# A change to a kernel

A Trainium2 kernel in Tile. Each change is traced through the code before it is run; then its result is given, and at the end why.

## The inputs

From the reference program:

~~~python
D_MODEL = 1024
BATCH = 1
SEQ = 256
DEPTH = 2
N_HEADS = 16
HEAD_DIM = D_MODEL // N_HEADS
D_FF = 4 * D_MODEL
N_A_LAYERS = DEPTH // 2
N_B_LAYERS = DEPTH - N_A_LAYERS
MOBA_BLOCK = 256
MOBA_TOPK = 3
MOBA_Q_CHUNK = 16
FOX_Q_BLOCK = 128
RMS_EPS = 1e-6
NEG_INF = -1e30
DEPTH_2 = 1
EXPAND = 2
D_MIX = EXPAND * D_MODEL
D_SSD = D_MIX // 2
D_MLA = D_MIX - D_SSD
SSD_HEAD_DIM = 64
SSD_HEADS = D_SSD // SSD_HEAD_DIM
SSD_GROUPS = 2
SSD_HPG = SSD_HEADS // SSD_GROUPS
SSD_STATE = 128
CONV_WIDTH = 4
CHUNK = 128
MLA_HEADS = 8
QK_NOPE = 64
QK_ROPE = 32
QK_DIM = QK_NOPE + QK_ROPE
V_HEAD = D_MLA // MLA_HEADS
Q_LORA = 384
KV_LORA = 256
ROPE_THETA = 10000.0
Q_BLOCK = 128
D_FF_2 = 2816
N_MOD = 9
EPS = 1e-6
D_CONV = D_SSD + 2 * SSD_GROUPS * SSD_STATE
IN_WIDTHS = (D_SSD, D_SSD, SSD_GROUPS * SSD_STATE, SSD_GROUPS * SSD_STATE,
             SSD_HEADS, Q_LORA, KV_LORA, QK_ROPE)
D_IN_PROJ = sum(IN_WIDTHS)
IN_SPLITS = tuple(int(v) for v in np.cumsum(IN_WIDTHS)[:-1])
def setup_inputs(seed=0):
    out = dict(first_inputs(seed))
    for name, value in second_inputs(seed + 1).items():
        if name != "x":
            out[name + "_2"] = value
    return out
def setup_inputs(seed=0):
    import zlib
    import numpy as np
    out = dict(_drawn_inputs(seed))
    spreads = {}
    factors = {'attn_norm': 8.0,
     'kv_norm': 8.0,
     'mlp_norm': 3.275,
     'final_norm': 2.708,
     'conv_b_2': 7.442,
     'd_skip_2': 7.442,
     'ssd_norm_w_2': 3.302,
     'q_norm_w_2': 8.0,
     'kv_norm_w_2': 3.142,
     'mla_norm_w_2': 3.257,
     'norm_ffn2_2': 3.438}
    for name, (base, spread) in spreads.items():
        noise = np.random.default_rng([zlib.crc32(name.encode()), seed]).standard_normal(out[name].shape)
        drawn = base * np.exp(spread * noise) if base else spread * noise
        out[name] = __import__('jax').numpy.asarray(drawn.astype(out[name].dtype))
    for name, factor in factors.items():
        out[name] = (out[name] * factor).astype(out[name].dtype)
    return out
~~~

## The kernel

This version passes the check below. Parts that the changes do not touch are left out, as marked.

~~~python
import math
from contextlib import ExitStack
import concourse.bass as bass
import concourse.tile as tile
from concourse import mybir
from concourse._compat import with_exitstack
from concourse.bass_isa import ReduceOp
F32 = mybir.dt.float32
F32R = mybir.dt.float32r
I32 = mybir.dt.int32
AF = mybir.ActivationFunctionType
OP = mybir.AluOpType
AX = mybir.AxisListType
S = 256
D = 1024
H = 16
NEG = -1e30
EPS = 1e-6
TP = 128
F2 = 2816
D_CONV = 1536
INV_FREQ = [10000.0 ** (-i / 16.0) for i in range(16)]
@with_exitstack
def kernel_body(ctx: ExitStack, tc: tile.TileContext, a: dict, out: bass.AP):
    nc = tc.nc
    PE, ACT, DVE, POOL = nc.tensor, nc.scalar, nc.vector, nc.gpsimd
    def pool(name, bufs, **kw):
        return ctx.enter_context(tc.tile_pool(name=name, bufs=bufs, **kw))
    WB, RB = 5, 5
    const = pool("const", 1)
    rawp = pool("rawp", RB)
    whp = pool("whp", WB)
    res = pool("res", 1)
    b4 = pool("b4", 5)
    s2 = pool("s2", 3)
    adap = pool("adap", 2)
    tiny = pool("tiny", 18)
    trp = pool("trp", 4)
    cbp = pool("cbp", 3)
    dram = pool("dram", 1, space=bass.MemoryType.DRAM)
    psa = pool("psa", 4, space=bass.MemoryType.PSUM)
    psm = pool("psm", 4, space=bass.MemoryType.PSUM)
    ctx.enter_context(tc.manual_schedule())
    def acc_ps(shape=(TP, 512)):
        return psa.tile(list(shape), F32, tag="acc", name="acc")
    def mm_ps(shape=(TP, 512)):
        return psm.tile(list(shape), F32, tag="mm", name="mm")
    BUFS = {"x": 4, "q": 12, "m": 10, "ra": 3, "rb": 6, "pr": 3, "pT": 4, "gm": 3, "rr": 1}
    def sb(tag, shape=(TP, 512), dt=F32, name=None):
        return s2.tile(list(shape), dt, tag=tag, name=name or tag, bufs=BUFS[tag])
    def big(shape=(TP, D), name="b", dt=F32):
        return b4.tile(list(shape), dt, tag="b", name=name)
    def tt(shape, name="t", dt=F32):
        return tiny.tile(list(shape), dt, tag="t", name=name)
    def f(ap):
        return ap.bitcast(F32)
    def tok(t):
        return slice(t * TP, (t + 1) * TP)
    def cols(s):
        return slice(s * 512, (s + 1) * 512)
    sides = []
    def start(gen):
        s = [gen, 1]
        sides.append(s)
        return s
    def advance(s):
        try:
            s[1] = next(s[0]) or 1
        except StopIteration:
            sides.remove(s)
    def tick():
        for s in list(sides):
            s[1] -= 1
            if s[1] <= 0:
                advance(s)
    def finish(*some):
        while any(s in sides for s in some):
            for s in some:
                if s in sides:
                    advance(s)
    def after_all(*some):
        while any(s in sides for s in some):
            yield 1
    plan = []
    ready = {}
    at = {"dma": 0, "prep": 0, "live": 0}
# ... lines 87 to 104 left out
    def load_ahead(most=RB):
        while at["dma"] < min(len(plan), at["prep"] + most):
            e = plan[at["dma"]]
            if e[0] is None:
                j, half, kk = e[1:]
                raw = rawp.tile([TP, 2, 512], F32, tag="raw", name="raw")
                src = a["w_ada_2"][0, kk * 256:(kk + 1) * 256, j * D + half * 512:j * D + half * 512 + 512]
            else:
                w, r, m, c0, n = e[:5]
                raw = rawp.tile([TP, m, n], F32, tag="raw", name="raw")
# ... lines 115 to 123 left out
    def prepare():
        i = at["prep"]
        raw, e = ready.pop(i), plan[i]
# ... lines 127 to 131 left out
        if e[6]:
            ready[i] = []
            for k in range(m):
                hi, lo = pair("q", (TP, n))
                ACT.copy(hi, raw[:, k])
                DVE.tensor_tensor(lo, raw[:, k], f(hi), op=OP.subtract)
                ready[i].append((hi, lo))
# ... lines 139 to 141 left out
        else:
            hi = whp.tile([TP, m, n], F32R, tag="wh", name="wh")
            lo = whp.tile([TP, m, n], F32R, tag="wl", name="wl")
        if gain is None:
            ACT.copy(hi, raw)
            (POOL if i in on_pool else DVE).tensor_tensor(lo, raw, f(hi), op=OP.subtract)
        else:
# ... lines 149 to 169 left out
    def done(i):
        ready.pop(i)
        if not (plan[i][6] or plan[i][7]):
            at["live"] -= 1
    def by_t(xT, t):
        return [(x[0][:, j, tok(t)], x[1][:, j, tok(t)]) for x in xT for j in range(4)]
    def part(p, xs, ws, first, last):
        for n, ((xh, xl), (wh, wl)) in enumerate(zip(xs, ws)):
            PE.matmul(p, lhsT=xh, rhs=wh, start=first and n == 0, stop=False)
            PE.matmul(p, lhsT=xh, rhs=wl, start=False, stop=False)
            PE.matmul(p, lhsT=xl, rhs=wh, start=False, stop=last and n == len(ws) - 1)
    def by_token(idx, xs, ps, first=True, last=True, token_first=False, after=None, before=None):
        at_k = [sum(plan[i][2] for i in idx[:n]) for n in range(len(idx))]
        order = [(n, t) for t in range(2) for n in range(len(idx))] if token_first else \
            [(n, t) for n in range(len(idx)) for t in range(2)]
        for n, t in order:
# ... lines 186 to 190 left out
            if t == 1:
                done(idx[n])
            if after is not None and n == len(idx) - 1:
                after(t)
            tick()
    def by_feature(idx, xT, ps, before=None):
# ... lines 197 to 213 left out
    def pair(tag, shape=(TP, 512)):
        return sb(tag, shape, F32R, tag + "h"), sb(tag, shape, F32R, tag + "l")
    def split(hi, lo, src):
        ACT.copy(hi, src)
        DVE.tensor_tensor(lo, src, f(hi), op=OP.subtract)
    def transposed_into(hi, lo, blocks):
        p = mm_ps((TP, len(blocks), TP))
        for j, b in enumerate(blocks):
            PE.transpose(p[:, j, :], b, ident)
        split(hi, lo, p)
    def blocks(x, n=4):
        return [x[:, k * TP:(k + 1) * TP] for k in range(n)]
    def transposed(bl, tag):
        hi, lo = pair(tag, (TP, len(bl), TP))
        transposed_into(hi, lo, bl)
        return [(hi[:, j, :], lo[:, j, :]) for j in range(len(bl))]
    def new_xT():
        return [pair("x", (TP, 4, S)) for _ in range(2)]
    def into_xT(xT, t, s, bl):
        if not xT:
            xT += new_xT()
        hi, lo = xT[s]
        transposed_into(hi[:, :, tok(t)], lo[:, :, tok(t)], bl)
    def hidden_part(q):
        hi, lo = pair("m", (TP, 2, S))
        split(hi, lo, q)
        return [(hi[:, j, :], lo[:, j, :]) for j in range(2)]
    def by_block(hT):
        return lambda t: [(x[:, tok(t)], y[:, tok(t)]) for x, y in hT]
    def square_sum(ss, i, x, n):
        junk = sb("ra", name="junk")
        ACT.activation(out=junk[:, 0:x.shape[1]], in_=x, func=AF.Square, scale=n ** -0.5, accum_out=ss[:, i:i + 1])
    def mean_square(parts, n, eps=EPS):
        ss = tt((TP, 2), "ss")
        for i, x in enumerate(parts):
            square_sum(ss, i, x, n)
        return total(ss, len(parts), eps)
    def total(ss, n, eps):
        v = tt((TP, 1), "v")
        if n == 2:
            POOL.tensor_scalar(v, ss[:, 0:1], ss[:, 1:2], eps, op0=OP.add, op1=OP.add)
        else:
            POOL.tensor_scalar(v, ss[:, 0:1], eps, None, op0=OP.add)
        return v
    def rsqrt(v):
        y = tt((TP, 1), "y")
        POOL.tensor_tensor(y, v, minus_half, op=OP.pow)
        return y
    def warm(func):
        ACT.activation(out=tt((TP, 1), "warm"), in_=minus_half, func=func)
    def halves(x):
        return [x[:, 0:512], x[:, 512:1024]]
    def row_bc(src, n, dst, queue=None):
        (queue or nc.gpsimd).dma_start(dst, src.unsqueeze(0).to_broadcast([TP, n]))
        return dst
# ... lines 269 to 282 left out
    ident = const.tile([TP, TP], F32)
    POOL.memset(ident, 0.0)
    POOL.affine_select(out=ident, in_=ident, pattern=[[-1, TP]], compare_op=OP.not_equal,
                       fill=1.0, base=0, channel_multiplier=1)
    minus_half = const.tile([TP, 1], F32)
    POOL.memset(minus_half, -0.5)
    h = [res.tile([TP, D], F32, name=f"h{t}") for t in range(2)]
    def columns(n, parts, queue):
        rows = sb("ra", (TP, TP), name="rows")
        r = 0
        for src in parts:
            m = src.shape[0]
            queue.dma_start(rows[r:r + m, :], src)
            r += m
        c = const.tile([TP, n], F32, name=f"cols{n}")
        p = mm_ps((TP, n))
        PE.transpose(p, rows[0:n, :], ident[0:n, 0:n])
        DVE.tensor_copy(c, p)
        return c
    def col_list(c, i, n):
        return [c[:, i + k:i + k + 1] for k in range(n)]
    def keep_warm(n):
        p = mm_ps((TP, TP))
        for _ in range(n):
            PE.transpose(p, ident, ident)
# ... lines 308 to 311 left out
    cols1 = const.tile([TP, 24], F32)
    cols2 = const.tile([TP, 89], F32)
    g_mlp = [col_list(cols1, 0, 8), col_list(cols1, 8, 8)]
    g_kv = col_list(cols1, 16, 8)
    def plan_attention(qkv, w_o):
        ids = {}
        for g in range(2):
            for n in ((2, 0, 1) if g == 0 else (0, 1, 2)):
                w, c0, gain = qkv[n]
                ids["qkv"[n], g] = slab(w, 0, 8, c0 + g * 512, 512, gain)
        for g in range(2):
            for s in range(2):
                ids["o", g, s] = slab(w_o, g * 512, 4, s * 512, 512)
        return ids
    def first_slabs(w, c0, n):
        return slab(w, 0, 6, c0, n, m=2, early=3)
    def plan_hidden(ups, w_down, cuts, rate, after=0, ahead=None, following=None):
        up, down = [], []
        for j in range(len(cuts) + 1):
# ... lines 331 to 344 left out
    MLP_CUTS = [(j * 512, 512) for j in range(8)]
    FFN_CUTS = [(0, 512), (2560, 256)] + [(j * 512, 512) for j in range(1, 5)]
# ... lines 347 to 356 left out
    X = {"dt": first["X"] + slab(w_in, 6 * TP, 2, 2560, 400), "ckv": slab(w_in, 0, 8, 2960, 288, m=2),
# ... lines 358 to 379 left out
    ones = const.tile([TP, TP], F32)
    POOL.memset(ones, 1.0)
    upper = const.tile([TP, TP], F32)
    POOL.affine_select(out=upper, in_=ones, pattern=[[1, TP]], compare_op=OP.is_ge,
                       fill=0.0, base=0, channel_multiplier=-1)
    after = const.tile([TP, TP], F32)
    POOL.affine_select(out=after, in_=ones, pattern=[[-1, TP]], compare_op=OP.is_gt,
                       fill=0.0, base=0, channel_multiplier=1)
    dist = const.tile([TP, S], F32)
    POOL.iota(dist, pattern=[[-1, S]], base=TP, channel_multiplier=1, allow_small_or_imprecise_dtypes=True)
    POOL.affine_select(out=dist, in_=dist, pattern=[[-1, S]], compare_op=OP.is_ge, fill=1e32,
                       base=TP, channel_multiplier=1)
    mask = const.tile([TP, S], F32)
    POOL.memset(mask, 0.0)
    POOL.affine_select(out=mask, in_=mask, pattern=[[-1, S]], compare_op=OP.is_ge, fill=NEG,
                       base=TP, channel_multiplier=1)
    ada = {}
    def ada_begin(n):
        acc = adap.tile([TP, 512], F32, tag="ada", name="ada")
        for q in range(2):
            i = 2 * n + q
            ACT.mul(acc[:, q * 256:(q + 1) * 256], b_ada, ident[:, i:i + 1])
        return acc
    def ada_step(raw, j, half, kk):
        n = 2 * j + half
        if kk == 0:
            if half == 0:
                ada[j] = dram.tile([1, D], F32, name=f"mod{j}")
# ... lines 408 to 422 left out
    def modulation(j):
        m = big(name="mod")
        nc.sync.dma_start(m, ada[j].to_broadcast([TP, D]))
        def gain():
            for s in range(2):
                g = row_bc(norm2[j // 3][cols(s)], 512, sb("rb", name="gn"), nc.sync)
                yield 6
                DVE.scalar_tensor_tensor(out=m[:, cols(s)], in0=m[:, cols(s)], scalar=1.0, in1=g,
                                         op0=OP.add, op1=OP.mult)
        if j % 3 == 1:
            start(gain())
        return m
    BY_HALF = (0, 0), (1, 0), (0, 1), (1, 1)
    PACE = [(3, 1, 3, 3, 8), (2, 1, 2, 4, 1), (3, 2, 3, 6, 2)]
    def attention(halves_, scores, biased, values, put, ready_v=lambda: True, pace=None, give=None):
        sc, pT = {}, {}
        spacing, waits = pace[0], pace[1:]
# ... lines 440 to 443 left out
            pr = sb("pr", (TP, nh, (t + 1) * TP))
# ... lines 445 to 460 left out
            o = sb("pT", (TP, nh * (t + 1), TP))
# ... lines 462 to 472 left out
        def weigh(i, o_T, rs):
            t, nh = halves_[i][:2]
            vs = values(i)
            o = mm_ps((TP, nh, vs[0][0].shape[1]))
            for j in range(nh):
                for kb in range(t + 1):
                    PE.matmul(o[:, j, :], lhsT=o_T[:, j * (t + 1) + kb, :], rhs=vs[j][kb], start=kb == 0, stop=kb == t)
            put(i, o, rs)
# ... lines 481 to 499 left out
    HALVES = [(0, 4, 0, 0), (0, 4, 0, 1), (1, 2, 0, 0), (1, 2, 0, 1), (1, 2, 4, 0), (1, 2, 4, 1)]
    def heads_attention(g, q, k, v, bias, mixT):
        mix = [None, None]
        def head(i, j):
            return HALVES[i][2] + HALVES[i][3] + 2 * j
        def scores(i):
# ... lines 506 to 517 left out
            return {i: got[0], i + 1: got[1]}
        def biased(i, pr, sc):
            t, nh = HALVES[i][:2]
            if bias is None:
# ... lines 522 to 528 left out
            for j in range(nh):
                hd = 8 * g + head(i, j)
                DVE.scalar_tensor_tensor(out=pr[:, j, :], in0=sc[:, j, :], scalar=bias["query"][:, t, hd:hd + 1], in1=mk,
                                         op0=OP.add, op1=OP.add)
        def give(i, pT):
            t, nh, h0, _ = HALVES[i]
            o = mm_ps((TP, nh, TP))
# ... lines 536 to 547 left out
        def run():
            yield 3
            yield from attention(HALVES, scores, biased, None, None, lambda: len(v) == 2, PACE[g], give)
# ... lines 551 to 553 left out
        def before(t, k):
            finish(chains[t][k // 4])
# ... lines 556 to 563 left out
                y = sb("ra", (TP, TP), name="rstdb")
# ... lines 565 to 570 left out
            r = sb("rr", (TP, S), name="rrow")
# ... lines 572 to 578 left out
            def before0(t, k):
                if g == 0:
                    before(t, k)
                    if t == 1 and second:
                        second.pop()()
                    if t == 1 and k == 4:
                        rt.append(start(roots(ps, v)))
                        if layer == 1:
                            start_bias()
            by_token(ids["v", g], lambda t: by_t(xT, t), ps, before=before0,
                     after=lambda t: g and evacuate(t, ps, v))
        def evacuate(t, ps, v):
            o = sb("q", name="vtok")
            ACT.mul(o, ps[t], rstd[t])
            v.append(o)
        def queries(n, g, before=()):
            ps = [acc_ps((TP, 2, S)) for _ in range(2)]
            by_feature(ids[n, g], xT, ps)
            finish(*before)
            got = []
            for p in ps:
                o = sb("q", (TP, 2, S), name=n + "T")
                DVE.scalar_tensor_tensor(out=o, in0=p, scalar=0.125 if n == "q" else 1.0,
                                         in1=rrow[0].unsqueeze(1).to_broadcast([TP, 2, S]), op0=OP.mult, op1=OP.mult)
                got.append(o)
            return got
# ... lines 605 to 609 left out
        def start_bias():
            fb.append(start(forget_bias(xT, rstd, bias)))
# ... lines 612 to 623 left out
        def last_mix(t):
            while len(mixT[1][t]) < 4:
                advance(chain1)
            return mixT[1][t]
        def update(t, s):
            DVE.tensor_tensor(h[t][:, cols(s)], acc[t][s], h[t][:, cols(s)], op=OP.add)
            next_chain(t, s)
        token_first([ids["o", 1, s] for s in range(2)], last_mix, acc, False, update, BY_HALF)
    def one_tile(ids, xs, acc, s):
        def products(t):
            n = 0
            for i in ids:
                ws = take(i)
                part(acc[t][s], xs(t)[n:n + len(ws)], ws, False, False)
                n += len(ws)
                if t == 1:
                    done(i)
                tick()
        products(0)
        return lambda: products(1)
# ... lines 644 to 685 left out
        def square(t, s):
            yield 2
            square_sum(ss[t], s, h[t][:, cols(s)], D)
            if s == 1:
                vs[t].append(total(ss[t], 2, EPS))
        def go(t, s):
            chains[t][s] = start(chain(t, s))
        return chains, go
    def residual_chain(first=False):
        xT, vs = [], [[], []]
        chains, go = raw_chain(xT, [None, None], vs, first)
        return xT, vs, chains, go
# ... lines 698 to 724 left out
            def before(k):
                if j == 0:
                    finish(chains[0][k // 4], chains[1][k // 4])
# ... lines 728 to 734 left out
                r = sb("ra", (TP, 2, S), name="relu")
                ACT.activation(out=r, in_=p, func=AF.Relu)
                q = sb("rb", (TP, 2, S), name="sq")
# ... lines 738 to 740 left out
        def update(t, s, p):
            DVE.scalar_tensor_tensor(out=h[t][:, cols(s)], in0=p, scalar=r2[t], in1=h[t][:, cols(s)],
                                     op0=OP.mult, op1=OP.add)
            next_chain(t, s)
        hidden(plans, MLP_CUTS, up, update, order)
    def forget_bias(xT, rstd, bias):
# ... lines 747 to 753 left out
        fT = sb("ra", (H, S), name="fT")
# ... lines 755 to 770 left out
        lfn = sb("ra", (TP, 2, TP), name="lfn")
# ... lines 772 to 776 left out
        pT = mm_ps((TP, S))
        for t in range(2):
            PE.matmul(p[:, t, :], lhsT=upper, rhs=lf[:, t, :], start=True, stop=t == 0)
            PE.matmul(pT[:, tok(t)], lhsT=lfn[:, t, :], rhs=upper, start=True, stop=t == 0)
            if t == 1:
                PE.matmul(p[:, t, :], lhsT=ones, rhs=lf[:, 0, :], start=False, stop=True)
                PE.matmul(pT[:, tok(t)], lhsT=lfn[:, 0, :], rhs=ones, start=False, stop=True)
        bias["query"] = c = const.tile([TP, 2, H], F32, name="c")
        ACT.copy(c, p)
        bias["key"] = k = const.tile([TP, S], F32R, name="ck")
        ACT.copy(k, pT)
        for i in (32, 96):
            DVE.tensor_tensor(k[i:i + 32], pT[i:i + 32], f(k[i:i + 32]), op=OP.subtract)
    const_tiles = {n: const.tile([TP, H], F32, name=n) for n in ("bf_bc", "dtb_bc", "a_bc", "ds_bc")}
    bf_bc, dtb_bc, a_bc, ds_bc = const_tiles.values()
    c_act = const.tile([TP, 8], F32)
    b_ada = const.tile([TP, 256], F32)
    sin = const.tile([TP, 2, 16], F32)
    cos = const.tile([TP, 2, 16], F32)
    wf = [const.tile([TP, 8, H], F32R, name=n) for n in ("wfh", "wfl")]
    def fill_columns(c, parts):
        rows = sb("rb", (TP, TP), name="rows")
        r = 0
        for src in parts:
            m = src.shape[0]
            nc.gpsimd.dma_start(rows[r:r + m, :], src)
            r += m
        yield 12
        p = mm_ps((TP, r))
        PE.transpose(p, rows[0:r, :], ident[0:r, 0:r])
        DVE.tensor_copy(c, p)
    head_of = []
    def heads_of():
        e = tt((TP, H), "e")
        POOL.tensor_tensor(e, ident[:, 0:H], ident[:, 32:32 + H], op=OP.add)
        for i in (64, 96):
            POOL.tensor_tensor(e, e, ident[:, i:i + H], op=OP.add)
        for g in range(2):
            x = big((TP, 8, TP), "of", F32R)
            POOL.tensor_copy(x, e[:, 8 * g:8 * g + 8].unsqueeze(2).to_broadcast([TP, 8, TP]))
            head_of.append(x)
    def setup():
        yield 8
        yield from fill_columns(cols1, [a["mlp_norm"].rearrange("l (k p) -> (l k) p", p=TP),
                                        a["kv_norm"].rearrange("(k p) -> k p", p=TP)])
        raw = sb("rb", (TP, 8, H), name="wf")
        nc.gpsimd.dma_start(raw, a["w_f"].rearrange("(k p) f -> p k f", p=TP))
        for n, t in (("b_f", bf_bc), ("dt_bias_2", dtb_bc), ("a_log_2", a_bc), ("d_skip_2", ds_bc)):
            row_bc(a[n] if n == "b_f" else a[n][0], H, t)
        POOL.tensor_tensor(raw, raw, cols1[:, 16:24].unsqueeze(2).to_broadcast([TP, 8, H]), op=OP.mult)
        POOL.tensor_copy(wf[0], raw)
        POOL.tensor_tensor(wf[1], raw, f(wf[0]), op=OP.subtract)
    def setup2():
# ... lines 830 to 844 left out
        turns = tt((TP, 2, 16), "turns")
        DVE.tensor_tensor(ang, pos.unsqueeze(2).to_broadcast([TP, 2, 16]),
                          freq.unsqueeze(1).to_broadcast([TP, 2, 16]), op=OP.mult)
        DVE.tensor_scalar(turns, ang, 1.0 / (2 * math.pi), 12582912.0, op0=OP.mult, op1=OP.add)
        DVE.tensor_scalar(turns, turns, 12582912.0, None, op0=OP.subtract)
# ... lines 850 to 860 left out
    def modulated(xT, t, src, ys, r, shift):
        for s in range(2):
            DVE.scalar_tensor_tensor(out=ys[s], in0=src[s], scalar=r, in1=shift[:, cols(s)], op0=OP.mult, op1=OP.add)
        yield 8 if t else 4
        into_xT(xT, t, 0, blocks(ys[0]))
        yield 1
        into_xT(xT, t, 1, blocks(ys[1]))
    def add_gated(acc, t, c, gate):
        y = sb("ra", (TP, c.stop - c.start), name="gated")
        DVE.tensor_tensor(y, acc, gate[:, c], op=OP.mult)
        DVE.tensor_tensor(h[t][:, c], h[t][:, c], y, op=OP.add)
    def norm_chain(shift, gain):
        xT, ss, ys, chains = [], [None, None], [[], []], [None, None]
        def part(t, s):
            if s == 0:
                ss[t] = tt((TP, 2), "ss")
            square_sum(ss[t], s, h[t][:, cols(s)], D)
            y = sb("rb", name="hn")
            DVE.tensor_tensor(y, h[t][:, cols(s)], gain[:, cols(s)], op=OP.mult)
            ys[t].append(y)
            if s == 1:
                yield 1
                r = rsqrt(total(ss[t], 2, EPS))
                yield from modulated(xT, t, ys[t], ys[t], r, shift)
        def go(t, s):
            chains[t] = start(part(t, s))
        return xT, chains, go
    def two_norms_chain(fin, shift, gain):
        xT, ss, su, u, chains = [], [None, None], [None, None], [[], []], [None, None]
        def part(t, s):
            if s == 0:
                ss[t], su[t] = tt((TP, 2), "ss"), tt((TP, 2), "su")
            y = sb("rb", name="u")
            DVE.tensor_tensor(y, h[t][:, cols(s)], fin[:, cols(s)], op=OP.mult)
            square_sum(ss[t], s, h[t][:, cols(s)], D)
# ... lines 896 to 898 left out
            if s == 1:
# ... lines 900 to 903 left out
                DVE.scalar_tensor_tensor(out=w, in0=v, scalar=EPS, in1=w, op0=OP.mult, op1=OP.add)
                rr, r = rsqrt(w), rsqrt(v)
                yield from modulated(xT, t, halves(h[t]), [sb("rb", name="hn") for _ in range(2)], rr, shift)
                start(residual(t, r))
        def residual(t, r):
            yield 1
            for s in range(2):
                DVE.tensor_scalar(h[t][:, cols(s)], u[t][s], r, None, op0=OP.mult)
        def go(t, s):
            chains[t] = start(part(t, s))
        return xT, chains, go
    def ready_tokens(chains):
        def before(t, k):
            finish(chains[t])
            if t == 1:
                hold.clear()
        return before
    def ffn(plans, xT, chains, gate, next_chain, between, tail=None):
        pending = []
        def first_up(ids):
            parts = [pair("m", (TP, 2, S)) for _ in range(2)]
            sg = []
            def gates(t):
                x = sb("ra", name="sg")
                ACT.activation(out=x, in_=ps[t], func=AF.Silu)
                sg.append(x)
            def chain(t, q):
                yield 4
                for i, (hi, lo) in enumerate(parts):
                    transposed_into(hi[:, :, tok(t)], lo[:, :, tok(t)], blocks(q)[2 * i:2 * i + 2])
            def products(t):
                q = sb("rb", name="gu")
                DVE.tensor_tensor(q, sg[t], ps[t], op=OP.mult)
                pending.append(start(chain(t, q)))
            ps = [mm_ps() for _ in range(2)]
            by_token(ids[0], lambda t: by_t(xT, t), ps, token_first=True,
                     before=ready_tokens(chains), after=gates)
            ps = [mm_ps() for _ in range(2)]
            by_token(ids[1], lambda t: by_t(xT, t), ps, token_first=True, after=products)
            return [(hi[:, j, :], lo[:, j, :]) for hi, lo in parts for j in range(2)]
        def up(j, ids):
# ... lines 945 to 951 left out
            for p in ps:
                x = sb("ra", (TP, 2, S), name="sg")
                ACT.activation(out=x, in_=p, func=AF.Silu)
                sg.append(x)
            if j == len(FFN_CUTS) - 1:
                warm(AF.Exp)
            ps = [mm_ps((TP, 2, S)) for _ in range(n // S)]
            by_feature(ids[1], xT, ps)
            finish(*pending)
            hT = []
            for x, p in zip(sg, ps):
                q = sb("rb", (TP, 2, S), name="gu")
                DVE.tensor_tensor(q, x, p, op=OP.mult)
                hT += hidden_part(q)
            return hT
        def update(t, s, p):
            add_gated(p, t, cols(s), gate() if callable(gate) else gate)
            next_chain(t, s)
        hidden(plans, FFN_CUTS, up, update, None, tail)
    def rope(dst, src, t, n):
        c, s = (x[:, t, :].unsqueeze(1).to_broadcast([TP, n, 16]) for x in (cos, sin))
        u1, u2 = src[:, :, 0:16], src[:, :, 16:32]
        m = [trp.tile([TP, n, 16], F32, tag="tr", name="tr") for _ in range(4)]
        for o, u, w in ((m[0], u1, c), (m[1], u2, s), (m[2], u2, c), (m[3], u1, s)):
            DVE.tensor_tensor(o, u, w, op=OP.mult)
        DVE.tensor_tensor(dst[:, :, 0:16], m[0], m[1], op=OP.subtract)
        DVE.tensor_tensor(dst[:, :, 16:32], m[2], m[3], op=OP.add)
    def head_T(x, name):
        p = mm_ps((TP, 4, TP))
        for i in range(4):
            PE.transpose(p[0:96, i, :], x[:, i, :], ident)
        o = sb("q", (TP, 4, TP), name=name)
        ACT.copy(o[0:96], p[0:96])
        return o
    def mixer(xT, chains, gate, next_chain, between):
        kern = [col_list(cols2, w * 12, 12) for w in range(4)]
        kbias = col_list(cols2, 48, 12)
        dtr = keep.tile([TP, 2, H], F32, name="dtr")
        dt = keep.tile([TP, 2, H], F32, name="dt")
        dA = keep.tile([TP, 2, H], F32, name="dA")
        decay = keep.tile([TP, H], F32, name="decay")
        ea = keep.tile([TP, H], F32, name="ea")
        kr = [keep.tile([TP, 32], F32, name=f"kr{t}") for t in range(2)]
        cqT, ckT, rq, rk = [[], []], [[], []], [None, None], [None, None]
        latent = []
        def steps():
            e = tt((TP, 2, H), "dte")
            DVE.scalar_tensor_tensor(out=e, in0=dtr, scalar=-1.0, in1=dtr, op0=OP.mult, op1=OP.min)
            ACT.activation(out=e, in_=e, func=AF.Exp)
            yield 4
            l1 = log1p_of(e, (TP, 2, H))
            DVE.scalar_tensor_tensor(out=dt, in0=dtr, scalar=0.0, in1=l1, op0=OP.max, op1=OP.add)
            DVE.scalar_tensor_tensor(out=dA, in0=dt, scalar=-1.0, in1=a_bc.unsqueeze(1).to_broadcast([TP, 2, H]),
                                     op0=OP.mult, op1=OP.mult)
            yield 8
            p = mm_ps((TP, 2, H))
            PE.matmul(p[:, 0, :], lhsT=after, rhs=dA[:, 0, :], start=True, stop=True)
            PE.matmul(p[:, 1, :], lhsT=upper, rhs=dA[:, 1, :], start=True, stop=True)
            ACT.activation(out=decay, in_=p[:, 0, :], func=AF.Exp)
            ACT.activation(out=ea, in_=p[:, 1, :], func=AF.Exp)
        def latent_chain(x, n, dst, r, t, eps_n):
            ss = tt((TP, 2), "ss")
            square_sum(ss, 0, x[:, 0:eps_n], eps_n)
            yield 4
            v = tt((TP, 1), "v")
            POOL.tensor_scalar(v, ss[:, 0:1], EPS, 96.0 if r is rq else 1.0, op0=OP.add, op1=OP.mult)
            r[t] = rsqrt(v)
            dst[t] += transposed(blocks(x, n), "m")
        def queries(t):
            DVE.tensor_tensor(dtr[:, t, :], ps1[t][:, 0:H], dtb_bc, op=OP.add)
            x = sb("rb", (TP, 384), name="cq")
            ACT.copy(x, ps1[t][:, H:400])
            latent.append(start(latent_chain(x, 3, cqT, rq, t, 384)))
            if t == 1:
                latent.append(start(steps()))
        def keys(t):
            x = sb("rb", (TP, 288), name="ckv")
            ACT.copy(x, ps2[t])
            latent.append(start(latent_chain(x, 2, ckT, rk, t, 256)))
            rope(kr[t].unsqueeze(1), x[:, 256:288].unsqueeze(1), t, 1)
        xs = lambda t: by_t(xT, t)
        ps1 = [acc_ps((TP, 400)) for _ in range(2)]
        by_token(X["dt"], xs, ps1, token_first=True, before=ready_tokens(chains), after=queries)
        ps2 = [acc_ps((TP, 288)) for _ in range(2)]
        by_token(X["ckv"], xs, ps2, after=keys)
        def conv(ps, c0, dsts):
            for i, (p, y) in enumerate(zip(ps, dsts)):
                for c in range(2):
                    cc = c0 + 2 * i + c
                    ACT.activation(out=y[:, c, :], in_=p[:, c, :], func=AF.Identity, scale=kern[3][cc], bias=kbias[cc])
                for c in range(2):
# ... lines 1043 to 1047 left out
                    yield 1
                th = sb("ra", (TP, 2, S), name="th")
                ACT.activation(out=th, in_=y, func=AF.Tanh)
                DVE.scalar_tensor_tensor(out=y, in0=th, scalar=1.0, in1=y, op0=OP.add, op1=OP.mult)
# ... lines 1052 to 1054 left out
        def by_head(x):
            return x.rearrange("p (h d) -> p h d", d=64)
        def inputs(g, ps):
            xf = [sb("rb", (TP, 2, S), name="xf") for _ in range(2)]
            yield from conv(ps, 4 * g, xf)
            yield 3
            for t in range(2):
# ... lines 1062 to 1064 left out
                x, y = sb("m", name="xs"), sb("m", name="xdt")
                ACT.copy(x, p.rearrange("p a b -> p (a b)"))
                for o, w in ((y, dt[:, t, 8 * g:8 * g + 8]), (x, ds_bc[:, 8 * g:8 * g + 8])):
                    POOL.tensor_tensor(by_head(o), by_head(x), w.unsqueeze(2).to_broadcast([TP, 8, 64]), op=OP.mult)
                xs_tok[t][g], xdt[t][g] = x, y
                yield 1
# ... lines 1071 to 1076 left out
        def query_heads(x, t):
            rope(x[:, :, 64:96], x[:, :, 64:96], t, 4)
            yield 5
            qT[t].append(head_T(x, "qT"))
        def key_heads(x, t):
            POOL.tensor_copy(x[:, :, 64:96], kr[t].unsqueeze(1).to_broadcast([TP, 4, 32]))
            yield 1
            kT[t].append(head_T(x, "kT"))
        for hf in range(2):
            ps = [mm_ps((TP, 4, 96)) for _ in range(2)]
            def q_out(t):
                x = sb("rb", (TP, 4, 96), name="qtok")
                ACT.mul(x, ps[t], rq[t])
                heads.append(start(query_heads(x, t)))
            by_token(X["uq", hf], lambda t: cqT[t], [p.rearrange("p a b -> p (a b)") for p in ps], after=q_out)
            ktok = [sb("rb", (TP, 4, 96), name="ktok") for _ in range(2)]
            vt = [sb("q", (TP, 4, TP), name="vt") for _ in range(2)]
            for q in range(2):
                ps = [mm_ps((TP, 2, 192)) for _ in range(2)]
                def kv_out(t):
                    ACT.mul(ktok[t][:, 2 * q:2 * q + 2, 0:64], ps[t][:, :, 0:64], rk[t])
                    ACT.mul(vt[t][:, 2 * q:2 * q + 2, :], ps[t][:, :, 64:192], rk[t])
                    if q == 1:
                        heads.append(start(key_heads(ktok[t], t)))
                        v[t].append(vt[t])
                by_token(X["ukv", hf, q], lambda t: ckT[t], [p.rearrange("p a b -> p (a b)") for p in ps],
                         after=kv_out)
        halves_ = [(0, 4, 0), (0, 4, 4)] + [(1, 2, g) for g in range(0, 8, 2)]
        ym = [big(name="ym") for _ in range(2)]
        ymT, yT = [[], []], [[], []]
        def scores(i):
            t, nh, g = halves_[i]
            p = mm_ps((TP, nh, (t + 1) * TP))
            for j in range(nh):
                hf, hd = divmod(g + j, 4)
                for kb in range(t + 1):
                    PE.matmul(p[:, j, tok(kb)], lhsT=qT[t][hf][0:96, hd, :], rhs=kT[kb][hf][0:96, hd, :],
                              start=True, stop=True)
            return {i: p}
        def biased(i, pr, sc):
            t, nh, g = halves_[i]
            mk = (mask[:, TP:S] if t == 0 else mask).unsqueeze(1).to_broadcast([TP, nh, (t + 1) * TP])
            DVE.tensor_tensor(pr, sc, mk, op=OP.add)
        def values(i):
            t, nh, g = halves_[i]
            return [[v[kb][(g + j) // 4][:, (g + j) % 4, :] for kb in range(t + 1)] for j in range(nh)]
        ss = [tt((TP, 2), "ss") for _ in range(2)]
        norms = []
        def put(i, o, rs):
            t, nh, g = halves_[i]
            DVE.tensor_tensor(ym[t][:, g * TP:(g + nh) * TP].rearrange("p (h d) -> p h d", d=TP), o,
                              rs.unsqueeze(2).to_broadcast([TP, nh, TP]), op=OP.mult)
            if (g + nh) % 4 == 0:
                norms.append(start(latent_norm(t, g // 4)))
# ... lines 1131 to 1137 left out
            yield 2
            for i in range(2):
                ACT.mul(ym[t][:, cols(i)], ym[t][:, cols(i)], r)
            for i in range(2):
                yield 3
                ymT[t] += transposed(blocks(ym[t][:, cols(i)]), "q")
        def latent_attention():
            yield from after_all(*heads)
            yield from attention(halves_, scores, biased, values, put, pace=PACE[2])
        conv_bc = start(conv(ps_bc, 8, [bT, cT]))
        ps = [acc_ps((TP, 2, S)) for _ in range(2)]
        mla = start(latent_attention())
        by_feature(X["xs", 0], xT, ps)
        in0 = start(inputs(0, ps))
        ps = [acc_ps((TP, 2, S)) for _ in range(2)]
        by_feature(X["xs", 1], xT, ps)
        def ssd(g):
            hs = slice(8 * g, 8 * g + 8)
            p = mm_ps((TP, TP))
            PE.transpose(p, bT[:, g, 0:TP], ident)
            bt = cbp.tile([TP, TP], F32, tag="cb", name="bt")
            ACT.copy(bt, p)
            xd = sb("rb", name="xdd")
            POOL.tensor_tensor(by_head(xd), by_head(xdt[0][g]), decay[:, hs].unsqueeze(2).to_broadcast([TP, 8, 64]),
                               op=OP.mult)
            cb = []
            for t in range(2):
                p = mm_ps((TP, TP))
                PE.matmul(p, lhsT=bT[:, g, tok(t)], rhs=cT[:, g, tok(t)], start=True, stop=True)
                x = cbp.tile([TP, TP], F32, tag="cb", name="cb")
                DVE.tensor_tensor(x, p, upper, op=OP.mult)
                cb.append(x)
            units = [(t, b) for t in range(2) for b in range(2)]
            ms = {}
            prev = None
            for s in range(len(units) + 2):
                if s < len(units):
                    t, b = units[s]
                    h0 = 8 * g + 4 * b
                    m = sb("gm", (TP, 4, TP))
                    POOL.tensor_tensor(m, after.unsqueeze(1).to_broadcast([TP, 4, TP]),
                                       dA[:, t, h0:h0 + 4].unsqueeze(2).to_broadcast([TP, 4, TP]), op=OP.mult)
                    ms[s] = m
                if s >= 2:
                    t, b = units[s - 2]
                    m, y = ms.pop(s - 2), xs_tok[t][g]
                    p = mm_ps((TP, 256))
                    for i in range(4):
                        c0 = (4 * b + i) * 64
                        PE.matmul(p[:, i * 64:(i + 1) * 64], lhsT=m[:, i, :], rhs=xdt[t][g][:, c0:c0 + 64],
                                  start=True, stop=True)
                    DVE.tensor_tensor(y[:, b * 256:(b + 1) * 256], y[:, b * 256:(b + 1) * 256], p, op=OP.add)
                if 1 <= s <= len(units):
                    t, b = units[s - 1]
                    m = ms[s - 1]
                    p = mm_ps((TP, 4, TP))
                    for i in range(4):
                        PE.matmul(p[:, i, :], lhsT=m[:, i, :], rhs=upper, start=True, stop=True)
                    ACT.activation(out=m, in_=p, func=AF.Exp)
                    DVE.tensor_tensor(m, m, cb[t].unsqueeze(1).to_broadcast([TP, 4, TP]), op=OP.mult)
                if s == 1:
                    p = mm_ps()
                    PE.matmul(p, lhsT=bt, rhs=xd, start=True, stop=True)
                    prev = sb("rb", name="prev")
                    ACT.copy(prev, p)
                if s == 3:
                    p = mm_ps()
                    PE.matmul(p, lhsT=cT[:, g, tok(1)], rhs=prev, start=True, stop=True)
                    yo = sb("ra", (TP, 8, 64), name="yo")
                    DVE.tensor_tensor(yo, by_head(p), ea[:, hs].unsqueeze(2).to_broadcast([TP, 8, 64]), op=OP.mult)
                    y = xs_tok[1][g]
                    DVE.tensor_tensor(y, y, yo.rearrange("p h d -> p (h d)"), op=OP.add)
                yield 2
        def gated(g, sz):
            for t in range(2):
                y = xs_tok[t][g]
                DVE.scalar_tensor_tensor(out=y, in0=sz[t], scalar=0.5, in1=y, op0=OP.mult, op1=OP.mult)
            ss = [tt((TP, 2), "ss") for _ in range(2)]
            for t in range(2):
                square_sum(ss[t], 0, xs_tok[t][g], 512)
            yield 2
            r = [rsqrt(total(ss[t], 1, EPS)) for t in range(2)]
            yield 3
            for t in range(2):
                y = xs_tok[t][g]
                DVE.tensor_scalar(y, y, r[t], None, op0=OP.mult)
            yield 2
            for t in range(2):
                yT[t] += transposed(blocks(xs_tok[t][g]), "m")
                yield 3
        def state_space(g, sz, *before):
            yield from after_all(*before)
            yield from ssd(g)
            while len(sz) < 2:
                yield 1
            if g == 1:
                warm(AF.Silu)
            yield from gated(g, sz)
# ... lines 1236 to 1239 left out
        for g in range(2):
            psz = [acc_ps() for _ in range(2)]
            def z_out(t):
                finish(mla)
                th = sb("ra", name="th")
                ACT.activation(out=th, in_=psz[t], func=AF.Tanh, scale=0.5)
                y = sb("pT", name="sz")
                DVE.scalar_tensor_tensor(out=y, in0=th, scalar=1.0, in1=psz[t], op0=OP.add, op1=OP.mult)
                sz[g].append(y)
            by_token(X["z", g], xs, psz, after=z_out)
            if g == 0:
                finish(in1)
# ... lines 1252 to 1266 left out
        def update(t, s):
            add_gated(acc[t][s], t, cols(s), gate)
            next_chain(t, s)
        def last_part(t):
            while len(yT[t]) < 8:
                advance(ssd1)
            return yT[t][4:8]
        token_first([X["out", 3, s] for s in range(2)], last_part, acc, False, update, rest=rest)
    for x, picks in ((A0["o", 0, 1], (0, 1)), (A0["o", 1, 1], (0, 1)), (A1["o", 0, 1], (0, 1)),
# ... lines 1276 to 1279 left out
        on_pool.update(x[n] for n in picks)
    keep = const
    squares = []
    xT, vs, chains, go = residual_chain(True)
    for t in range(2):
        for s in range(2):
            go(t, s)
    hold.append(True)
    midway.append(lambda: finish(chains[0][0]))
    second.append(lambda: (hold.clear(), start(setup())))
# ... lines 1290 to 1294 left out
    def ahead0(j):
        if j == 0:
            start(setup2())
        elif j == 5:
            heads_of()
# ... lines 1300 to 1304 left out
    def ahead1(j):
        if j in (3, 4, 5):
            mods[j - 3] = modulation(j - 3)
        elif j == 6:
            warm(AF.Silu)
            fin = row_bc(a["final_norm"], D, big(name="fin"))
            late["ffn1"] = two_norms_chain(fin, mods[0], mods[1])
    mlp(1, M1, cur[0], cur[1], cur[2], lambda t, s: late["ffn1"][2](t, s), ahead1, None)
    def ahead2(j):
        if j in (3, 4, 5):
            mods[j] = modulation(j)
        if j == 5:
            late["mix"] = norm_chain(mods[3], mods[4])
    ffn(F1, late["ffn1"][0], late["ffn1"][1], mods[2], lambda t, s: late["mix"][2](t, s), ahead2)
    def ahead3():
        mods.update((i, modulation(i)) for i in range(6, 8))
        late["ffn2"] = norm_chain(mods[6], mods[7])
    mixer(late["mix"][0], late["mix"][1], mods[5], lambda t, s: late["ffn2"][2](t, s), ahead3)
    def ahead4(j):
        if j == 4:
            mods[8] = modulation(8)
        elif j == 2:
            late["fin"] = row_bc(a["norm_final_2"], D, big(name="fin"))
# ... lines 1328 to 1344 left out
    def go_last(t, s, c=None):
        if (t, s) == (1, 1) and c is None:
            return
        if (t, s) not in z:
            z[t, s] = sb("rb", name="z")
        c0, n = c if c else (0, 512)
        hc = slice(s * 512 + c0, s * 512 + c0 + n)
# ... lines 1352 to 1372 left out
_INS = ['x', 'attn_norm', 'moba_w_qkv', 'fox_w_q', 'w_o', 'kv_norm', 'w_kv', 'w_f', 'b_f', 'mlp_norm',
# ... lines 1374 to 1378 left out
_OUTS = [((1, 256, 1024), 'float32')]
def kernel(**inputs):
# ... lines 1381 to 1387 left out
    for name in _INS:
        a = _np.ascontiguousarray(inputs[name])
        arrays[f"in_{name}_dram"] = a
        args[name] = nc.dram_tensor(f"in_{name}_dram", a.shape, _mybir.dt.from_np(a.dtype), kind="ExternalInput").ap()
    outs = []
    for i, (shape, dtype) in enumerate(_OUTS):
        dt = _mybir.dt.from_np(_np.dtype(dtype))
        outs.append(nc.dram_tensor(f"out_{i}_dram", shape, dt, kind="ExternalOutput").ap())
# ... lines 1396 to 1401 left out
~~~

## The check

Each version is built for the chip and then run in the instruction-level simulator with its race detector on. The run must end, and the outputs must be finite and agree with the reference within bounds. A version can fail by a data race, a semaphore race, a deadlock, NaN or inf, wrong values, a read of memory that it has not written, or a refusal by the build. The simulator fills memory that was never written with NaN and refuses most reads of bytes that still belong to an earlier tile. Tile gives a tile its slot at its first write; tiles of one tag take their slots in the order in which the code first writes them, while other ready work may be reordered; a deadlock over slots is found when the kernel is built.

## Change 1, to the kernel above

~~~diff
--- before.py
+++ after.py
@@ -45,7 +45,7 @@
         return psa.tile(list(shape), F32, tag="acc", name="acc")
     def mm_ps(shape=(TP, 512)):
         return psm.tile(list(shape), F32, tag="mm", name="mm")
-    BUFS = {"x": 4, "q": 12, "m": 10, "ra": 3, "rb": 6, "pr": 3, "pT": 4, "gm": 3, "rr": 1}
+    BUFS = {"x": 4, "q": 12, "m": 10, "ra": 3, "rb": 6, "pr": 3, "pT": 4, "gm": 1, "gx": 2, "rr": 1}
     def sb(tag, shape=(TP, 512), dt=F32, name=None):
         return s2.tile(list(shape), dt, tag=tag, name=name or tag, bufs=BUFS[tag])
     def big(shape=(TP, D), name="b", dt=F32):
@@ -989,6 +989,8 @@
         dtr = keep.tile([TP, 2, H], F32, name="dtr")
         dt = keep.tile([TP, 2, H], F32, name="dt")
         dA = keep.tile([TP, 2, H], F32, name="dA")
+        dAp = [keep.tile([TP, 2, H], F32R, name="dAp") for _ in range(2)]
+        after_r = keep.tile([TP, TP], F32R, name="after_r")
         decay = keep.tile([TP, H], F32, name="decay")
         ea = keep.tile([TP, H], F32, name="ea")
         kr = [keep.tile([TP, 32], F32, name=f"kr{t}") for t in range(2)]
@@ -1003,6 +1005,8 @@
             DVE.scalar_tensor_tensor(out=dt, in0=dtr, scalar=0.0, in1=l1, op0=OP.max, op1=OP.add)
             DVE.scalar_tensor_tensor(out=dA, in0=dt, scalar=-1.0, in1=a_bc.unsqueeze(1).to_broadcast([TP, 2, H]),
                                      op0=OP.mult, op1=OP.mult)
+            split(*dAp, dA)
+            ACT.copy(after_r, after)
             yield 8
             p = mm_ps((TP, 2, H))
             PE.matmul(p[:, 0, :], lhsT=after, rhs=dA[:, 0, :], start=True, stop=True)
@@ -1171,13 +1175,6 @@
             ms = {}
             prev = None
             for s in range(len(units) + 2):
-                if s < len(units):
-                    t, b = units[s]
-                    h0 = 8 * g + 4 * b
-                    m = sb("gm", (TP, 4, TP))
-                    POOL.tensor_tensor(m, after.unsqueeze(1).to_broadcast([TP, 4, TP]),
-                                       dA[:, t, h0:h0 + 4].unsqueeze(2).to_broadcast([TP, 4, TP]), op=OP.mult)
-                    ms[s] = m
                 if s >= 2:
                     t, b = units[s - 2]
                     m, y = ms.pop(s - 2), xs_tok[t][g]
@@ -1189,12 +1186,19 @@
                     DVE.tensor_tensor(y[:, b * 256:(b + 1) * 256], y[:, b * 256:(b + 1) * 256], p, op=OP.add)
                 if 1 <= s <= len(units):
                     t, b = units[s - 1]
-                    m = ms[s - 1]
                     p = mm_ps((TP, 4, TP))
-                    for i in range(4):
-                        PE.matmul(p[:, i, :], lhsT=m[:, i, :], rhs=upper, start=True, stop=True)
+                    for i, m in enumerate(ms[s - 1]):
+                        PE.matmul(p, lhsT=after_r, rhs=m, start=i == 0, stop=i == 1)
+                    m = ms[s - 1] = sb("gm", (TP, 4, TP))
                     ACT.activation(out=m, in_=p, func=AF.Exp)
                     DVE.tensor_tensor(m, m, cb[t].unsqueeze(1).to_broadcast([TP, 4, TP]), op=OP.mult)
+                if s < len(units):
+                    t, b = units[s]
+                    h0 = 8 * g + 4 * b
+                    ms[s] = [sb("gx", (TP, 4, TP), F32R) for _ in range(2)]
+                    for m, d in zip(ms[s], dAp):
+                        POOL.tensor_tensor(m, upper.unsqueeze(1).to_broadcast([TP, 4, TP]),
+                                           f(d)[:, t, h0:h0 + 4].unsqueeze(2).to_broadcast([TP, 4, TP]), op=OP.mult)
                 if s == 1:
                     p = mm_ps()
                     PE.matmul(p, lhsT=bt, rhs=xd, start=True, stop=True)
~~~

### Trace

1. The hunks, in order.
 - `BUFS`: `"gm"` goes from 3 slots to 1, and a new tag `"gx"` gets 2 slots. Both hold (128, 4, 128) four-byte tiles, 2 KiB per partition.
 - `mixer` allocations: two tiles `dAp` of (128, 2, 16) F32R from one comprehension, both `name="dAp"`, and one `after_r` of (128, 128) F32R. All come from `keep`.
 - `steps`: `split(*dAp, dA)` (an ACT copy and a DVE subtract) and `ACT.copy(after_r, after)` before `yield 8`.
 - `ssd`, removed block: the POOL build of `m` in `"gm"` at the top of each trip.
 - `ssd`, middle block: four matmuls against `upper` become two over a whole `mm` bank, with `after_r` stationary. The `"gm"` tile is now allocated at the Exp.
 - `ssd`, added block: after the Exp, two `"gx"` tiles are written by POOL from `upper` and `f(d)`.

2. Slot counts. Old `"gm"`: 3 × 2 KiB = 6 KiB. New: 1 × 2 + 2 × 2 = 6 KiB. The additions in `keep` are at most 128 + 128 + 512 = 768 bytes per partition before padding. Growth is small and the full total cannot be formed.

3. The `dAp` allocation. `keep = const`, and `const = pool("const", 1)`, so each tag in this pool has one slot. The new line is `dAp = [keep.tile([TP, 2, H], F32R, name="dAp") for _ in range(2)]`. It passes no `tag` and no `bufs`. Do the two tiles get two slots or one? With no tag given, the tag is the tile's name, and tiles of one tag share the pool's `bufs` slots. Both are named `dAp`, so there is one tag with one slot.
 The printed neighbours of the same form keep names apart: `kr` uses `name=f"kr{t}"`, `h` uses `name=f"h{t}"`, `wf` uses `"wfh"` and `"wfl"`, and `const_tiles` uses `name=n`. Lists meant to share a name elsewhere come from tags with several slots, such as `"rb"` with 6.

4. The first writes under one slot. `split(*dAp, dA)` expands to two instructions:
 - `ACT.copy(hi, src)` is the first write of `dAp[0]`, which takes the only slot.
 - `DVE.tensor_tensor(lo, src, f(hi), op=OP.subtract)` is the first write of `dAp[1]`, which needs that slot.

 When can the slot come free? It is released only after all accessors of `dAp[0]`. One accessor is this same DVE subtract, which reads `f(hi)`. Others are the POOL multiplies in `ssd`, through `for m, d in zip(ms[s], dAp)`, with d = `dAp[0]` for units 0 to 3 of each group. Those multiplies are written later than the subtract.
 So the subtract needs a slot whose release waits for the subtract itself. No ordering of other ready work breaks that circle. The slot request has no solution, and a deadlock over slots is found when the kernel is built.

5. Is `dAp` ready before its first reader in `ssd`? The split stands beside the write of `dA`, before `yield 8`, and `decay` is written after that yield. `ssd` reads `decay` for `xd` ahead of the loop, so any run in which `decay` has been written has also issued the split. The lines that start `state_space` are left out, but this relation does not depend on them.

6. `"gx"` with 2 slots, trips by hand for one group.
 - s=0: only the added block runs. Tiles A0 and A1 take both slots.
 - s=1: the matmuls read A0 and A1 (`for i, m in enumerate(ms[s - 1])`). Then `ms[0]` becomes a `"gm"` tile G0. The added block then writes B0 and B1 after the last reads of A0 and A1.
 - s=2: `ms.pop(0)` yields G0 and four matmuls read it. Then B0 and B1 are read, G1 takes the single `"gm"` slot after G0's last read, and C0 and C1 follow.
 - s=4: unit 2 is popped, the pair of unit 3 is read, and G3 is written. `s < 4` is false, so no new pair is made.
 - s=5: only G3 is popped and read.

 Each reuse stands after the last read of the previous tile in code order, so one `"gm"` slot and two `"gx"` slots suffice within a group. Whether groups 0 and 1 could interleave depends on left-out lines, and nothing is concluded from them.

7. Does the rewritten product keep its value? The old p[j, i, l] is the sum over k of after[k, j] · dA[k, h0+i] · upper[k, l]. The new form has stationary `after_r`[k, j] and moving upper[k, l] · dAp[k, h0+i], summed over the two parts, which is the same sum. Indices and orientation agree with `cb`, whose free axis is also l.
 Entries of `after` are 0 or 1, so rounding them to F32R loses nothing, and a product of a rounded part with 0 or 1 stays exact. The pair hi, lo carries `dA` as elsewhere in the kernel.

8. PSUM rules. `p` is (128, 4, 128) float32, 512 values, 2 KiB, exactly one bank. The Trainium skill's PSUM page limits one matmul output to one bank, and each of the two matmuls meets that. `start=i == 0` clears the bits of this bank once, and the second matmul accumulates on all the same columns. No other group is open in this tile, so this closes.

9. Engine legality. POOL reads `upper` and `f(d)` from SBUF and writes SBUF, and touches no PSUM. `POOL.tensor_tensor(wf[1], raw, f(wf[0]), ...)` already writes F32R through POOL. Both matmul operands are F32R. In `steps`, `after` is the outer constant tile, the same name that the next matmul uses as `lhsT`.

10. Weighing. The loop, the algebra, the bank use and the readiness of `dAp` hold. The fault is the pair of equally named tiles in a one-buffer pool: `dAp[1]` can be written only after `dAp[0]` is released, while `dAp[0]` is read by that very write and by the POOL multiplies of `ssd`. It holds on every schedule and comes before any simulated instruction. The forecast is a slot deadlock reported while the kernel is built. The remaining doubt is whether the builder really derives the tag from the explicit name.

Verdict before the run: it deadlocks (chance of passing: 12 in 100).

### Result

The version deadlocked.

~~~text
DeadlockException: Deadlock detected!
Tile dAp_8822 (needed by I-9019, InstTensorTensor from kernel.py::218) is waiting for a slot of tag 'dAp' (without tag= or offset=, a tile's tag is its name) of pool 'const' (bufs=1); all of that tag's slots are held by dAp_8821.
Tile raw_9043 (needed by I-9044, InstDMACopy from kernel.py::118) is waiting for a slot of tag 'raw' (without tag= or offset=, a tile's tag is its name) of pool 'rawp' (bufs=5); all of that tag's slots are held by raw_8902, raw_8908, raw_8955, raw_8973, raw_9025.
If the tiles on a line above must be live at the same time, raise bufs= for their tag or give some of them another tag.
  line 1400, in kernel: with _tile.TileContext(nc) as tc:
~~~

## Trying a fix

Step 4 found it: tag 'dAp' of pool 'const' (bufs=1) is held by dAp_8821, `dAp[0]`, while I-9019, the InstTensorTensor of `split` at line 218, needs the slot for dAp_8822, `dAp[1]`, and reads `dAp[0]`. Distinct names, as for `kr`, supply two slots.

~~~diff
--- before.py
+++ after.py
@@ -990,5 +990,5 @@
         dt = keep.tile([TP, 2, H], F32, name="dt")
         dA = keep.tile([TP, 2, H], F32, name="dA")
-        dAp = [keep.tile([TP, 2, H], F32R, name="dAp") for _ in range(2)]
+        dAp = [keep.tile([TP, 2, H], F32R, name=f"dAp{i}") for i in range(2)]
         after_r = keep.tile([TP, TP], F32R, name="after_r")
         decay = keep.tile([TP, H], F32, name="decay")
~~~

Tags `dAp0` and `dAp1` each own one slot, so the subtract no longer waits for a tile it reads; the `raw` line of the message likely only followed. The second slot adds 128 bytes per partition, and the full total is not printed. What the first fault may have hidden is the order over the single `gm` slot and two `gx` slots if the two groups overlap, and the accuracy of the split product. Within one group the order closes, so a pass is likely. Chance of passing: 80 in 100.

The patched version passed the check.

The pass confirms that one slot for each part ends the build's deadlock, and that no waiting `raw` tile remains, so that wait was indeed a consequence. The patch cures the fault and keeps the whole change, with no added ordering; it gives up 128 bytes per partition before padding. The message names another remedy too: raising `bufs=` for the tag `dAp` to 2. The patched version was not run on a chip.

## Why change 1 failed

The rule that decides the case is that a tile with neither `tag=` nor `offset=` takes its name as its tag, and tiles of one tag share that tag's slots; the message states it. A slot is released only after all accessors of its tile, so an instruction that reads one tile cannot wait for that tile's slot to write another. Before the change `dA` was a single tile under its own name, and the printed calls of `split` were given pairs from tags with several slots.

On a chip. The build stops while the instructions are being ordered, so no program exists and nothing reaches a chip.

The trace in hindsight. Steps 3 and 4 decided it, and both hold. The doubt that closes step 10, whether the builder derives the tag from the explicit name, is settled by the message's own words. The patched version keeps the new loop, the two `"gx"` slots, the single `"gm"` slot and the F32R product of steps 5 to 9, so its pass supports those steps in the simulator. Step 6 left open whether groups 0 and 1 interleave; the patched version shows no slot deadlock from it. The trace did not mention the waiting `raw` tile.

To carry over. When a change creates several tiles under one tag, or under one name with no tag, count how many must be live at once and compare that with the tag's slots. Tiles whose uses do not overlap may share a slot. Tiles needed by one instruction, such as the hi and lo of a split, cannot: they need separate names or tags, or enough `bufs`.
